# A change to a kernel

A Trainium2 kernel in Tile. Each change is traced through the code before it is run; then its result is given, and at the end why.

## The inputs

From the reference program:

~~~python
D_MODEL = 1024
BATCH = 1
SEQ = 2048
DEPTH = 1
DEC_BATCH = 8
DEC_SEQ = 16
PAST_LEN = 512
CHUNK = 64
HEAD_DIM = 64
N_FOX = 6
N_RWKV = 6
N_MEM = 4
W_FOX = N_FOX * HEAD_DIM
W_RWKV = N_RWKV * HEAD_DIM
W_MEM = N_MEM * HEAD_DIM
D_MIX = W_FOX + W_RWKV + W_MEM
N_MEM_TOK = 256
LORA_W = 32
LORA_A = 32
Q_BLOCK = 128
NORM_EPS = 1e-6
GN_EPS = 64e-5
FOX_COLS = 4 * W_FOX + N_FOX
RWKV_COLS = 4 * W_RWKV + LORA_W + LORA_A
MEM_COLS = 2 * W_MEM
N_IN = FOX_COLS + RWKV_COLS + MEM_COLS
kernel_name = "fox_rwkv7_memxattn_streaming_step"
_drawn_inputs = setup_inputs
def setup_inputs(seed: int = 0) -> dict:
    key = jax.random.key(seed)
    ks = iter(jax.random.split(key, 48))
    def nrm(shape, s=1.0):
        return s * jax.random.normal(next(ks), shape, jnp.float32)
    def gain(shape):
        return 1.0 + 0.05 * nrm(shape)
    return {
        "x_prompt": nrm((BATCH, SEQ, D_MODEL)),
        "x_sample": nrm((DEC_BATCH, DEC_SEQ, D_MODEL)),
        "mem_prompt": nrm((BATCH, N_MEM_TOK, D_MODEL)),
        "cache_fox_k": nrm((DEPTH, DEC_BATCH, PAST_LEN, N_FOX, HEAD_DIM)),
        "cache_fox_v": nrm((DEPTH, DEC_BATCH, PAST_LEN, N_FOX, HEAD_DIM)),
        "cache_fox_logf": jax.nn.log_sigmoid(2.0 + nrm((DEPTH, DEC_BATCH, PAST_LEN, N_FOX))),
        "cache_mem_k": nrm((DEPTH, DEC_BATCH, N_MEM_TOK, N_MEM, HEAD_DIM)),
        "cache_mem_v": nrm((DEPTH, DEC_BATCH, N_MEM_TOK, N_MEM, HEAD_DIM)),
        "state_rwkv": nrm((DEPTH, DEC_BATCH, N_RWKV, HEAD_DIM, HEAD_DIM), 0.3),
        "state_rwkv_shift": nrm((DEPTH, DEC_BATCH, 1, RWKV_COLS)),
        "norm_g": gain((DEPTH, D_MODEL)),
        "w_in": nrm((DEPTH, D_MODEL, N_IN), D_MODEL ** -0.5),
        "fox_q_g": gain((DEPTH, HEAD_DIM)),
        "fox_k_g": gain((DEPTH, HEAD_DIM)),
        "fox_b_f": 2.0 + 0.1 * nrm((DEPTH, N_FOX)),
        "rwkv_mu": jax.random.uniform(next(ks), (DEPTH, RWKV_COLS), jnp.float32, 0.1, 0.9),
        "rwkv_w0": -0.5 + 0.5 * nrm((DEPTH, W_RWKV)),
        "rwkv_w_up": nrm((DEPTH, LORA_W, W_RWKV), 0.3 * LORA_W ** -0.5),
        "rwkv_a0": 0.1 * nrm((DEPTH, W_RWKV)),
        "rwkv_a_up": nrm((DEPTH, LORA_A, W_RWKV), 0.5 * LORA_A ** -0.5),
        "rwkv_k_k": 0.85 + 0.05 * nrm((DEPTH, W_RWKV)),
        "rwkv_k_a": gain((DEPTH, W_RWKV)),
        "rwkv_r_k": 0.1 * nrm((DEPTH, W_RWKV)),
        "rwkv_gn_w": gain((DEPTH, W_RWKV)),
        "rwkv_gn_b": 0.01 * nrm((DEPTH, W_RWKV)),
        "mem_norm_g": gain((DEPTH, D_MODEL)),
        "w_mem_kv": nrm((DEPTH, D_MODEL, 2 * W_MEM), D_MODEL ** -0.5),
        "mem_q_g": gain((DEPTH, HEAD_DIM)),
        "mem_k_g": gain((DEPTH, HEAD_DIM)),
        "w_out": nrm((DEPTH, D_MIX, D_MODEL), D_MIX ** -0.5),
    }
def setup_inputs(seed=0):
    import zlib
    import numpy as np
    out = dict(_drawn_inputs(seed))
    spreads = {}
    factors = {'cache_fox_logf': 3.513,
     'fox_q_g': 21.475,
     'rwkv_k_k': 89.248,
     'rwkv_gn_w': 4.286,
     'rwkv_gn_b': 34.599,
     'mem_q_g': 21.369}
    for name, (base, spread) in spreads.items():
        noise = np.random.default_rng([zlib.crc32(name.encode()), seed]).standard_normal(out[name].shape)
        drawn = base * np.exp(spread * noise) if base else spread * noise
        out[name] = __import__('jax').numpy.asarray(drawn.astype(out[name].dtype))
    for name, factor in factors.items():
        out[name] = (out[name] * factor).astype(out[name].dtype)
    return out
~~~

## The kernel

This version passes the check below. Parts that the changes do not touch are left out, as marked.

~~~python
import collections
import math
from contextlib import ExitStack
import concourse.bass as bass
import concourse.tile as tile
from concourse import mybir
from concourse._compat import with_exitstack
F32 = mybir.dt.float32
F32R = mybir.dt.float32r
BF16 = mybir.dt.bfloat16
AF = mybir.ActivationFunctionType
ALU = mybir.AluOpType
AX = mybir.AxisListType
D = 1024
KC = 8
XKB = 8
VGP = 0
FIN = 1
MX = 0
OUT = 1
SAMP = ((0, 2), (1, 2), (2, 2))
# ... lines 22 to 28 stand in the diff
X0, X3, X1, X2 = 0.02, 0.35, 0.6, 0.8
CUT = ((0, 3, 5, 8), (0, 3, 5, 8), (0, 3, 5, 8), (0, 2, 4, 8))
TP = 2048
NT = 2176
NTT = 17
FQ, FK, FV, FG = 0, 384, 768, 1158
RW = 1542
LORA = RW + 1152
RG = RW + 1216
MQ, MG = 3142, 3398
EPS = 1e-6
GN_EPS = 64e-5
C0 = math.exp(-0.5)
NEG = -1.0e30
V_G, V_MG, V_MU, V_W0, V_A0, V_KK, V_KA, V_RK, V_GNW, V_GNB = 0, 8, 16, 29, 32, 35, 38, 41, 44, 47
NV = 50
@with_exitstack
def kernel_body(ctx: ExitStack, tc: tile.TileContext, I: dict, O: dict):
    nc = tc.nc
    V, S, G, PE, SY = nc.vector, nc.scalar, nc.gpsimd, nc.tensor, nc.sync
    VG = G if VGP else V
    def mm(out, lhsT, rhs, start=True, stop=True):
        PE.matmul(out, lhsT, rhs, start=start, stop=stop, skip_group_check=True)
    def tt(e, out, a, b, op):
        e.tensor_tensor(out=out, in0=a, in1=b, op=op)
    def stt(out, a, s, b, op0, op1):
        V.scalar_tensor_tensor(out=out, in0=a, scalar=s, in1=b, op0=op0, op1=op1)
    def ts(e, out, a, s1, s2, op0, op1):
        e.tensor_scalar(out=out, in0=a, scalar1=s1, scalar2=s2, op0=op0, op1=op1)
    def bc(ap, shape):
        while len(ap.shape) < len(shape):
            ap = ap.unsqueeze(len(ap.shape))
        return ap.to_broadcast(shape)
    M, A_, SUB, MAX = ALU.mult, ALU.add, ALU.subtract, ALU.max
    pools = _Pools(tc)
# ... lines 64 to 77 left out
    ident = ct("ident", [128, 128])
    SY.dma_start(ident, I["ident"])
    vec = ct("vec", [128, NV])
# ... lines 81 to 96 left out
    np_d = dt("np_d", [48, 512])
    def rsqrt_small(out, ssum, n, scale, eps):
        ts(V, out, ssum, scale, eps, M, A_)
        tt(G, out, out, mhalf[:, :n], ALU.pow)
    with ExitStack() as p1:
        c1 = pools(p1, "c1")
        def c1t(name, shape, dtype=F32):
            return c1.tile(shape, dtype, tag=name, name=name)
# ... lines 105 to 110 stand in the diff
        vh = c1t("vh", [128, 24])
        HW0, HA0, NKK, HKK, HKA, OHKA, GW5, GB5 = 0, 3, 6, 9, 12, 15, 18, 21
        for dst, src, s1, s2 in ((HW0, V_W0, 0.5, 0.0), (HA0, V_A0, 0.5, 0.0), (NKK, V_KK, -1.0, 0.0),
                                 (HKK, V_KK, 0.5, 0.0), (HKA, V_KA, 0.5, 0.0), (OHKA, V_KA, -0.5, 1.0),
                                 (GW5, V_GNW, 0.5, 0.0), (GB5, V_GNB, 0.5, 0.0)):
            ts(V, vh[:, dst:dst + 3], vec[:, src:src + 3], s1, s2, M, A_)
        WUP = c1t("WUP", [96, 2, 384], F32R)
        shp = c1t("shp", [128, 13, 8])
        SY.dma_start(shp, I["shiftT"])
        tt(V, shp, shp, bc(vec[:, V_MU:V_MU + 13], [128, 13, 8]), M)
        sho = c1t("sho", [128, 13, 9])
        carry = c1t("carry", [128, 13])
        V.memset(carry, 0.0)
        LW = c1t("LW", [96, 2, 640], F32R)
        ST = c1t("ST", [128, 3, 64])
        V.memset(ST, 0.0)
# ... lines 127 to 135 stand in the diff
        sm = pools(p1, "sm", bufs=2)
# ... lines 137 to 143 stand in the diff
        def wd_load(*parts, src="w_in"):
            where, n = [], 0
            for c0, w in parts:
                if where and where[-1][0] + where[-1][1] == c0:
                    where[-1][1] += w
                else:
                    where.append([c0, w, n])
                n += w
            key = (src, *parts)
            kept = split.get(key)
            if kept is None and src == "w_in":
# ... lines 155 to 174 left out
            out = pj.tile([128, 512], F32, tag="pj", name="pjd")
# ... lines 176 to 183 left out
        def prep_x(tok0, n, xtok, xT, gcol, tiles=None, between=lambda: None):
            nt = n // 128
# ... lines 186 to 191 left out
            for t0, t1 in ((0, 2), (2, 5)) if first else ((0, nt),):
                c0, c1 = 128 * t0, 128 * t1
                for t in range(t0, t1):
                    if first:
                        if t % 2 == 0:
                            two = rv.tile([128, 2, D], F32, tag="gm" if t < 4 else "su", name="xt", bufs=2 if t < 4 else 1)
                        xt = two[:, t % 2]
                    r0 = TP if t == 4 else tok0 + 128 * t
# ... lines 200 to 210 left out
                pb = pj.tile([128, 512], F32, tag="pj", name="pb")
# ... lines 212 to 216 left out
                for k in range(KC):
                    if not t0:
                        xk.append(tiles[k] if tiles else xs_.tile([128, 2, 640], F32R, tag="xk", name="xk", bufs=XKB))
# ... lines 220 to 226 left out
                            raw = rv.tile([128, 640], F32, tag=("bk", "bt")[k - 6], name="xraw")
# ... lines 228 to 264 left out
        def forget_cols(src, where):
# ... lines 266 to 268 left out
            pt = pj.tile([128, 512], F32, tag="pj", name="pf")
            for t in range(n // 128):
                PE.transpose(pt[:, 6 * t:6 * t + 6], sb[:, 128 * t:128 * t + 128], ident[64:70, 64:70])
            for a, m, r0 in where:
                t0, t1, nt = a // 128, r0 // 128, m // 128
                tt(V, fl[:, t1:t1 + nt, :], pt[:, 6 * t0:6 * (t0 + nt)].rearrange("p (t h) -> p t h", h=6),
                   bf_b.unsqueeze(1).to_broadcast([128, nt, 6]), A_)
        def lora_in(hl, xk, blocks, it, tok0):
            xs, xss = shifted(hl, 0, 64, 12, xk, blocks, it, "l", 6, tok0)
            for src, off, n in ((xs, 0, 512), (xss, 512, 128)):
                if src is None:
                    continue
                for j in range(2):
                    tmp = rw.tile([32, 512], F32, tag=("e1", "e3")[j], name="ltmp")[:, :n]
                    S.activation(tmp, src[32 * j:32 * j + 32, :n], AF.Identity if j else AF.Tanh)
                    hi = LW[0:32, j, off:off + n]
                    V.tensor_copy(hi, tmp)
# ... lines 286 to 297 stand in the diff
            col = lambda base: vh[:, base + p:base + p + 1]
            t_ = {}
            for nm in ("e1", "e2", "e3", "e5"):
# ... lines 301 to 306 stand in the diff
            za = ps.tile([128, 512], F32, tag="ra", name="za")
            mm(za[:, :n], WUP[:, 1, 128 * p:128 * (p + 1)], LW[:, 1, lo_:lo_ + n])
            S.activation(e3, za[:, :n], AF.Tanh, bias=col(HA0), scale=0.5)
            S.activation(e5, g, AF.Tanh, scale=0.5)
            gt = g
            stt(gt, e5, 1.0, g, A_, M)
            ts(V, e1, e1, 0.5, 0.5, M, A_)
            V.tensor_tensor_scan(e2, reset[:, 512:640] if sample else reset[:, 0:512], e1, 0.0, M, A_)
            wx = WX[0][:, :nseg * (seg + 1)].rearrange("p (s t) -> p s t", t=seg + 1)
            V.memset(wx[:, :, 0:1], 1.0)
            S.activation(wx[:, :, 1:seg + 1], seg3(e2), AF.Exp, scale=-C0)
            S.activation(iw, e2, AF.Exp, scale=C0)
# ... lines 319 to 358 stand in the diff
            S.copy(eh, e1)
            tt(G, el, e1, eh.bitcast(F32), SUB)
            mm(pbn[:, :n], bones, eh, stop=False)
            mm(pbn[:, :n], bones, el, start=False)
            bv = rv.tile([128, 512], F32, tag="bv", name="bv", bufs=2)[:, :n]
            stt(bv, pbn[:, :n], 0.5, v, M, M)
            nl = 8 * nch
            xd = rv.tile([128, 8, 32], F32, tag="xd", name="xd", bufs=2)
            G.memset(xd[:, :nch], 0.0)
            blk = lambda t, h: t[4 * nch * h:4 * nch * (h + 1), :].rearrange("(c b) (i t) -> b i c t", b=4, t=16)
            ld = dt("ld", [64, 256], bufs=2)
            for h in range(2):
                for b in range(4):
                    r0 = 64 * h + 16 * b
                    SY.dma_start(blk(ld, h)[b], gm[r0:r0 + 16, h, :nch, 16 * b:16 * b + 16])
# ... lines 374 to 376 left out
            for t in range(1, 15):
                w = tmp[:nl, :t * (15 - t)].rearrange("p (a b) -> p a b", b=15 - t)
                tt(V, w, bc(yt[:, 0:t, t:t + 1], [nl, t, 15 - t]),
                   yt[:, t:t + 1, t + 1:].to_broadcast([nl, t, 15 - t]), M)
                tt(V, yt[:, 0:t, t + 1:], yt[:, 0:t, t + 1:], w, A_)
            V.memset(yt.rearrange("p a b -> p (a b)")[:, 0:256:17], 1.0)
            ld2 = dt("ld2", [64, 256], bufs=2)
            SY.dma_start(ld2[:nl, :], yt.rearrange("p a b -> p (a b)"))
            for h in range(2):
# ... lines 386 to 393 stand in the diff
                    V.memset(xtb[64 * h:64 * h + 32, :nch, 32:64], 0.0)
            else:
                xt_ = rv.tile([128, 8, 32], F32, tag="x1", name="x1")
                g1 = rv.tile([128, 8, 32], F32, tag="g1", name="g1")
                V.transpose(xt_, xd)
                gp = pg.tile([128, 16, 32], F32, tag="gr", bufs=2, name="gw")
                for c in range(nch):
                    for q in range(4):
                        qq = slice(32 * q, 32 * q + 32)
                        mm(gp[qq, c, :], gm[qq, q // 2, c, 32 * (q % 2):32 * (q % 2) + 32], xt_[qq, c, :])
                S.copy(g1, gp[:, 0:8, :])
                for c in range(nch):
                    for q in range(4):
                        qq = slice(32 * q, 32 * q + 32)
                        mm(gp[qq, 8 + c, :], g1[qq, c, :], xd[qq, c, :])
                stt(xd[:, :, 16:32], gp[:, 8:16, 16:32], first16, xd[:, :, 16:32], M, A_)
                V.transpose(xt_, xd)
                gp = pg.tile([128, 16, 32], F32, tag="gr", bufs=2, name="gx")
                for c in range(nch):
                    for a in (0, 64):
                        mm(gp[a + 32:a + 64, c, :], gm[a:a + 32, a // 64, c, 32:64], xt_[a:a + 32, c, :])
                for a in (0, 64):
                    S.copy(g1[a + 32:a + 64], gp[a + 32:a + 64, 0:8, :])
                for c in range(nch):
                    for a in (0, 64):
                        mm(gp[a:a + 32, 8 + c, :], g1[a + 32:a + 64, c, :], xd[a + 32:a + 64, c, :])
                for a in (0, 64):
                    S.copy(xtb[a:a + 32, :, 32:64], gp[a:a + 32, 8:16, :])
# ... lines 422 to 430 stand in the diff
                        z = bk[:, c, a, :].rearrange("p (s t) -> p s t", t=16)
                        tt(G, z, z, bc(wc[:, 4 * c:4 * c + 4], [128, 4, 16]), M)
# ... lines 433 to 568 stand in the diff
                    pt = pg.tile([128, 512], F32, tag="gr", bufs=2, name="pst")
                    for s in range(4):
                        PE.transpose(pt[0:64, 128 * s:128 * s + 128], so[:, c, s, :], ident)
                    sst = rv.tile([64, 4, 2, 64], F32, tag="gm", name="sst", bufs=2)
                    S.copy(sst, pt[0:64, :].rearrange("p (s h k) -> p s h k", h=2, k=64))
                    for h in range(2):
                        SY.dma_start(O["rs_s"][4 * c:4 * c + 4, 2 * p + h].rearrange("s v k -> v s k"), sst[:, :, h, :])
        turned = []
        def after(*step):
# ... lines 578 to 580 left out
            if step:
                turned.append(step)
        GAIN = {"q": qg8[:, 0, :], "m": qg8[:, 1, :], "k": gains[:, 0, :], "K": gains[:, 1, :], "v": None, "V": None}
        def rows(ap, t0, nt):
# ... lines 585 to 592 left out
        def normed(o_, whats):
            nt, nh = o_.shape[1], o_.shape[2]
            sq = sm.tile([128, 8, 64], F32, tag="nsq", name="nsq", bufs=1)[:, :nt * nh]
# ... lines 596 to 607 left out
        def put(out, parts, t0):
            nt, n = out.shape[1], len(parts)
# ... lines 610 to 621 left out
        def columns(parts):
            base = {"q": FQ, "k": FK, "v": FV, "m": MQ, "K": 0, "V": 256}
# ... lines 624 to 628 left out
                out = pj.tile([128, 2, 256], F32, tag="pj", name="pjt")
# ... lines 630 to 642 left out
        def turn(sb, off, nb, part, tok0):
            pt = pj.tile([128, 512], F32, tag="pj", name="ptok")
            for t in range(nb // 128):
                PE.transpose(pt[:, 128 * t:128 * t + 128], sb[:, 128 * t:128 * t + 128], ident)
            for a, m, r0 in spans(tok0, off, nb):
                put(pt[:, a:a + m].rearrange("p (t c) -> p t c", c=128), [part], r0 // 128)
# ... lines 649 to 656 left out
        def pair(xk, blocks, tok0, *two):
            at = lambda w, c: {"f": FG, "g": MG, "m": MQ}[w] + c
            hl = wd_load(*((at(w, c), 128) for w, c in two))
            for j, (w, c) in enumerate(two):
                if w == "m":
                    narrow(hl, 128 * j, (w, c), xk, blocks, tok0)
                else:
                    gate(hl, 128 * j, (fg_d if w == "f" else mg_d)[c:c + 128], xk, blocks, tok0)
        def constants():
            for dst, a, b in ((qg8, "fox_q_g", "mem_q_g"), (gains, "fox_k_g", "mem_k_g")):
                SY.dma_start(dst[:, 0, :], I[a].partition_broadcast(128))
                SY.dma_start(dst[:, 1, :], I[b].partition_broadcast(128))
            ts(V, qg8, qg8, 0.125, None, M, ALU.bypass)
            mg, mG = (x.rearrange("p a b -> p (a b)") for x in (maskG, I["maskG"]))
            for dst, src in ((bones, I["bones"]), (mg, mG), (reset[:, 0:512], I["reset"][:, 0:512]),
                             (reset[:, 512:640], I["reset"][:, 512:640])):
# ... lines 673 to 678 stand in the diff
                raw = xs_.tile([128, 512], F32, tag="xraw", name="uraw", bufs=3)[0:32, 0:384]
                SY.dma_start(raw, I[n])
                S.copy(WUP[0:32, j, :], raw)
                S.copy(WUP[32:64, j, :], WUP[0:32, j, :].bitcast(F32))
                tt(V, WUP[64:96, j, :], raw, WUP[0:32, j, :].bitcast(F32), SUB)
        def forget():
            tri = sm.tile([128, 2, 128], F32, tag="nsq", name="tri", bufs=1)
            SY.dma_start(tri, I["tri"])
            tl = sm.tile([128, 512], F32, tag="gth", name="forget")
            lf, *w = (tl[:, 102 * j:102 * j + 102] for j in range(4))
            flf = fl.rearrange("p t h -> p (t h)")
            ts(V, w[0], flf, -1.0, None, M, ALU.bypass)
            tt(V, w[0], w[0], flf, MAX)
            S.activation(w[0], w[0], AF.Exp, scale=-1.0)
            ts(V, w[1], w[0], 1.0, 2.0, M, A_)
            V.reciprocal(w[1], w[1])
# ... lines 695 to 705 left out
            pc = ps.tile([128, 512], F32, tag="ra", name="pc")
# ... lines 707 to 717 left out
            pn = ps.tile([128, 512], F32, tag="ra", name="pn")
            PE.transpose(pn[0:96, 0:128], nck.rearrange("p h t -> p (h t)"), ident)
            nr = sm.tile([96, 128], F32, tag="w4", name="nr", bufs=1)
# ... lines 721 to 723 left out
        def memory_x():
            tiles = [rw.tile([128, 2, 256], F32R, tag=t_, name="xm") for t_ in ("e1", "e2", "e3", "e5", "xsk", "xsr")]
            tiles.append(rv.tile([128, 2, 256], F32R, tag="xsg", name="xm", bufs=2))
            tiles.append(rv.tile([128, 2, 256], F32R, tag="bv", name="xm", bufs=2))
            memx.extend(prep_x(0, 256, I["mem"], I["memT"], V_MG, tiles))
        def last_columns():
            V.memset(sho[64:128, 12, :], 0.0)
            for c0 in range(0, 13, 4):
                cn = min(4, 13 - c0)
                pt = ps.tile([128, 512], F32, tag="ra", name="psh")
# ... lines 734 to 742 left out
        def finish():
            if waiting:
                scanned.append(rwkv_scan(*rwkv_mid(*waiting.pop())))
# ... lines 746 to 748 left out
        for it in range(4):
            samp = it == 0
            tok0, n = 512 * it, 640 if samp else 512
# ... lines 752 to 759 left out
            nt, t0 = n // 128, 4 * it
# ... lines 761 to 765 left out
            for p in range(3):
# ... lines 767 to 772 left out
                waiting.append(rwkv_in(p, *(cols[x][0] for x in "krvg"), False, tok0))
                if samp:
                    scols.append([cols[x][1] for x in "krvg"])
                if (it, p) in SAMP:
# ... lines 777 to 779 left out
                    waiting.append(rwkv_in(q, *scols[q], True, TP))
# ... lines 781 to 798 left out
        pt = ps.tile([128, 512], F32, tag="ra", name="pst")
        for p in range(3):
            PE.transpose(pt[0:64, 128 * p:128 * p + 128], ST[:, p, :], ident)
        sst = rv.tile([64, 6, 64], F32, tag="gm", name="sstp", bufs=2)
        S.copy(sst, pt[0:64, 0:384].rearrange("p (h k) -> p h k", k=64))
        SY.dma_start(O["rs_p"].rearrange("h v k -> v h k"), sst)
    with ExitStack() as p2:
# ... lines 806 to 838 left out
        def split_keys(k1, k2, src, n):
            src = src[:, :n]
# ... lines 841 to 844 left out
        def turned_in(src, n):
            t_ = c2.tile([128, 4, 128], F32, tag="tok", name="tok", bufs=3)[:, :n // 128]
            SY.dma_start(t_, src.rearrange("(t p) c -> p t c", p=128))
            pt = qa.tile([128, 512], F32, tag="pt", bufs=PTB, name="pt")
# ... lines 849 to 860 left out
        def fox_keys(U, hp):
            cs = slice(128 * hp, 128 * hp + 128)
            U["K1"], U["K2"], U["vt"] = [], [], []
            def block(g0):
# ... lines 865 to 867 left out
                pt = turned_in(k_d[gs, cs], 512)
# ... lines 869 to 879 left out
        def mem_keys(U, hp):
            cs = slice(128 * hp, 128 * hp + 128)
            def step():
                m = big("Km", F32R)
                U["vt"] = [values_in(m[:, 1024:1540], mv_d[:, cs], 2)]
                pt = turned_in(mk_d[:, cs], 256)
# ... lines 886 to 891 left out
        def queries(U, q, qsrc, qb, hp, fox):
            s_ = "" if fox else "m"
            def load():
                pt = turned_in(qsrc, 512)
# ... lines 896 to 902 left out
                for h in range(2):
                    src = pt[64 * h:64 * h + 64]
# ... lines 905 to 908 left out
            def fox_max(h, t, c0, nk):
                n = min(512, nk - c0)
                pm = qb_.tile([128, 512], F32, tag="pm", name="pm", bufs=PMB)
# ... lines 912 to 920 left out
                pm = qb_.tile([128, 512], F32, tag="pm", name="pm", bufs=PMB)
# ... lines 922 to 932 left out
                pr = qa.tile([128, 512], F32, tag="pt", bufs=PTB, name="pr")
# ... lines 934 to 957 left out
                pS = qc.tile([128, 512], F32, tag="pS", name="pS", bufs=PSB)
# ... lines 959 to 1018 left out
                R["gt"] = lt.tile([128, 512], F32, tag="gt", name="gt", bufs=1)
# ... lines 1020 to 1045 left out
                pt = qa.tile([128, 512], F32, tag="pt", bufs=PTB, name="pt3")
# ... lines 1047 to 1067 left out
                pS = qb_.tile([128, 512], F32, tag="pm", name="pS3", bufs=PMB)
# ... lines 1069 to 1075 left out
                    pN = qb_.tile([128, 512], F32, tag="pm", name="pN3", bufs=PMB)
# ... lines 1077 to 1090 left out
            def turn(h):
                PT = R["PT"] = R["D"][:, 1280:1920].rearrange("p (a b) -> p a b", b=128)
                for g0 in range(0, nall // 128, 4):
                    gn = min(4, nall // 128 - g0)
                    pt = qa.tile([128, 512], F32, tag="pt", bufs=PTB, name="pt3b")
                    for t in range(gn):
                        PE.transpose(pt[:, 128 * t:128 * t + 128], R["sb"][:, 128 * (g0 + t):128 * (g0 + t) + 128], ident)
                    S.copy(PT[:, g0:g0 + gn, :], pt[:, :128 * gn].rearrange("p (a b) -> p a b", b=128))
            def values(h):
                rr = slice(64 * h, 64 * h + 64)
                po = qa.tile([128, 512], F32, tag="pt", bufs=PTB, name="po3")
# ... lines 1102 to 1148 left out
                py = qa.tile([128, 512], F32, tag="pt", bufs=PTB, name="py")
# ... lines 1150 to 1179 left out
                py = qa.tile([128, 512], F32, tag="pt", bufs=PTB, name="py")
# ... lines 1181 to 1222 left out
        at, mix = 0, []
        def spread(steps, a, b, kind):
            mix.extend((a + (b - a) * (i + .5) / len(steps), kind, i, f) for i, f in enumerate(steps))
# ... lines 1226 to 1228 left out
        for j, (_, main, nend) in enumerate(units):
# ... lines 1230 to 1257 left out
_WEIGHTS = (0.0, 0.15, 0.3, 0.45)
_STAY = (0, 2500)
_LOOSE = ("pt", "pj")
# ... lines 1261 to 1263 left out
    def __call__(self, ctx, name, bufs=1, space=None):
        pool = ctx.enter_context(self.tc.tile_pool(name=name, bufs=bufs, **({"space": space} if space else {})))
# ... lines 1266 to 1272 left out
    for _, k in dims[1:]:
# ... lines 1274 to 1278 left out
        at = [off]
        for st, k in dims:
# ... lines 1281 to 1317 left out
        space = lambda a: str(getattr(a.tensor, "_space", ""))
# ... lines 1319 to 1375 left out
    history, deps, tiles, tile = {}, [], [], {}
    for k, i in enumerate(ins):
        use, dep = _touched(i), {}
# ... lines 1379 to 1397 left out
    ins, eng, cost, deps, tiles, tile = prog
# ... lines 1399 to 1432 left out
    for p, (space, below) in pools.below.items():
# ... lines 1434 to 1440 left out
        self.shape, self.free, self.base, self.last, self.turned, self.cells = None, {}, 0, -1e9, -1e9, {}
# ... lines 1442 to 1454 left out
        s, _ = self.starts(c, ready)
# ... lines 1456 to 1469 left out
def _schedule(prog, runs, over, weight, stay, loose=(), rank=None):
    ins, eng, cost, deps, tiles, tile = prog
    nodes, node = runs
    count = len(nodes)
    of = [eng[m[0]] for m in nodes]
    before = [sorted({node[j] for k in m for j in deps[k]} - {x}) for x, m in enumerate(nodes)]
# ... lines 1476 to 1493 left out
    after = [sorted({q for n in used[x] for q in over.get(pool[n], ())}) for x in range(count)]
    pooled, below, at, own = {}, [0] * count, 0, [0] * count
# ... lines 1496 to 1518 left out
    array, held = _Array(), {"DVE": [], "Pool": []}
    ready, end, done, start = [0] * count, [0] * count, [False] * count, [0] * count
    released, alive, wire, base, order = {}, set(), 0, 0, []
# ... lines 1522 to 1540 left out
    while len(order) < count:
# ... lines 1542 to 1563 left out
        _, _, x, e, s, r = best
# ... lines 1565 to 1583 left out
        else:
            wait = 0
            if e == "DVE" and c.shares:
                wait = max([b - s for a, b, z in held["Pool"][-4:] if a < s < b and (c.two or z.reads)], default=0)
            elif e == "Pool":
                wait = max([b - s for a, b, z in held["DVE"][-4:] if a < s < b and (z.two or c.reads)], default=0)
            free[e], end[x] = s + wait + c.own, s + wait + c.time
            if e == "Pool" or c.shares and e == "DVE":
                held[e].append((s + wait, free[e], c))
# ... lines 1593 to 1609 left out
    over, runs = _overlaps(pools, prog[-1]), _visits(prog)
    _, _, start = min((_schedule(prog, runs, over, w, stay, _LOOSE) for w in _WEIGHTS for stay in _STAY),
                      key=lambda x: x[0])
    at = {}
# ... lines 1614 to 1623 left out
    nc.cur_bb.bb.instructions = out + sorted(part, key=lambda x: at[x.name])
# ... lines 1625 to 1674 left out
    it, tt = np.meshgrid(i % 64, i % 64, indexing="ij")
    causal = np.where(i[None, :] < 64, it < tt, it <= tt)
    same = it // 16 == tt // 16
# ... lines 1678 to 1708 left out
~~~

## The check

Each version is built for the chip and then run in the instruction-level simulator with its race detector on. The run must end, and the outputs must be finite and agree with the reference within bounds. A version can fail by a data race, a semaphore race, a deadlock, NaN or inf, wrong values, a read of memory that it has not written, or a refusal by the build. The simulator fills memory that was never written with NaN and refuses most reads of bytes that still belong to an earlier tile. Tile gives a tile its slot at its first write; tiles of one tag take their slots in the order in which the code first writes them, while other ready work may be reordered; a deadlock over slots is found when the kernel is built.

## Change 1, to the kernel above

~~~diff
--- before.py
+++ after.py
@@ -22,7 +22,7 @@
 PMB, PSB, PB, HB, LB, LAG, NKB, BIG, POB, PTB = 2, 2, 2, 5, 5, 3, 4, 7, 1, 3
 PL = "G"
 FILL = 0
-WRAW, WHL = 2, 5
+WRAW, WHL = 2, 4
 PART = 0.8
 XW = -1
 XH = 0.98
@@ -105,6 +105,7 @@
         maskG = c1t("maskG", [128, 2, 128], BF16)
         reset = c1t("reset", [128, 640], BF16)
         bones = c1t("bones", [128, 128], F32R)
+        centre = c1t("centre", [128, 128])
         seqm = c1t("seqm", [128, 4])
         omu = c1t("omu", [128, 13])
         ts(V, omu, vec[:, V_MU:V_MU + 13], -1.0, 1.0, M, A_)
@@ -127,9 +128,7 @@
         AR0 = [c1t(f"AR0_{j}", [128, 2, 512]) for j in range(2)]
         WX = [c1t(f"WX_{j}", [128, 8 * 65]) for j in range(1)]
         XT = [c1t(f"XT_{j}", [128, 8, 64]) for j in range(2)]
-        sv = [c1t(f"sv_{j}", [128, 2, 8]) for j in range(2)]
         for j in range(2):
-            V.memset(sv[j], 1.0)
             G.memset(XT[j], 0.0)
         first16 = c1t("first16", [128, 1])
         rv = pools(p1, "rv")
@@ -137,7 +136,7 @@
         rw = pools(p1, "rw")
         xs_ = pools(p1, "xs")
         ws = pools(p1, "ws", bufs=WHL)
-        pj = pools(p1, "pj", bufs=4, space=bass.MemoryType.PSUM)
+        pj = pools(p1, "pj", bufs=3, space=bass.MemoryType.PSUM)
         pg = pools(p1, "pg", bufs=2, space=bass.MemoryType.PSUM)
         ps = pools(p1, "ps", space=bass.MemoryType.PSUM)
         split = {}
@@ -286,12 +285,27 @@
                     V.tensor_copy(LW[64:96, j, off:off + n], hi.bitcast(F32))
                     tt(V, LW[32:64, j, off:off + n], tmp, hi.bitcast(F32), SUB)
         state = {"n": 0}
-        blocks8 = [(h, i, j) for h in range(2) for i in range(2) for j in range(2)]
+        quarters = [(0, 0), (1, 1), (0, 1), (1, 0)]
+        def at(h, a=0):
+            return slice(64 * (h ^ a), 64 * (h ^ a) + 64)
+        def per_head(sq, nt):
+            pss = ps.tile([128, 512], F32, tag="ra", name="pss")
+            for t in range(nt):
+                mm(pss[:, 2 * t:2 * t + 2], sq[:, 128 * t:128 * t + 128], bones[:, 0:128:64].bitcast(F32))
+            r = sm.tile([128, 8], F32, tag="inv", name="inv")[:, :2 * nt]
+            V.tensor_copy(r, pss[:, :2 * nt])
+            return r
+        def spread(r, nt, pool, tag):
+            out = pool.tile([128, 512], F32, tag=tag, name="spr")
+            for t in range(nt):
+                for h in range(2):
+                    mm(out[at(h), 128 * t:128 * t + 128], r[:, 2 * t + h:2 * t + h + 1].to_broadcast([128, 64]), ident)
+            return out[:, :128 * nt]
         def rwkv_in(p, k, r, v, g, sample, tok0):
             n, seg, nseg, nch = (128, 16, 8, 2) if sample else (512, 64, 8, 8)
             j = state["n"] % 2
             state["n"] += 1
-            ar, xtb, svt = AR0[j], XT[j], sv[j]
+            ar, xtb, nt = AR0[j], XT[j], n // 128
             lo_ = 512 if sample else 0
             seg3 = lambda ap: ap.rearrange("p (s t) -> p s t", t=seg)
             ch3 = lambda ap: ap.rearrange("p (c t) -> p c t", t=64)
@@ -301,6 +315,10 @@
                 t_[nm] = rw.tile([128, 512], F32, tag=nm, name=nm)[:, :n]
             e1, e2, e3, e5 = (t_[x] for x in ("e1", "e2", "e3", "e5"))
             iw = e2
+            S.activation(ar[:, 1, :n], k, AF.Square, scale=vec[:, V_KK + p:V_KK + p + 1])
+            inv = per_head(ar[:, 1, :n], nt)
+            V.tensor_scalar_max(inv, inv, 1e-24)
+            V.reciprocal(inv, inv)
             zw = ps.tile([128, 512], F32, tag="ra", name="zw")
             mm(zw[:, :n], WUP[:, 0, 128 * p:128 * (p + 1)], LW[:, 0, lo_:lo_ + n])
             S.activation(e1, zw[:, :n], AF.Tanh, bias=col(HW0), scale=0.5)
@@ -319,40 +337,26 @@
             wc = sm.tile([128, 8], F32, tag="wc", name="wc")
             V.tensor_copy(wc, wx[:, :, seg])
             stt(seg3(ar[:, 0, :n]), seg3(k), col(NKK), wx[:, :, 0:seg], M, M)
+            tt(V, ar[:, 0, :n], ar[:, 0, :n], spread(inv, nt, ps, "ra"), M)
             tt(V, seg3(ar[:, 1, :n]), seg3(r), wx[:, :, 1:seg + 1], M)
             ts(G, e5, e3, col(HKA), col(OHKA), M, A_)
             tt(G, e5, k, e5, M)
             stt(e3, e3, 1.0, iw, A_, M)
             bk = rv.tile([128, 8, 2, 64], F32, tag="bk", name="bk")
-            for h in range(2):
-                rr = slice(64 * h, 64 * h + 64)
-                stt(bk[rr, :nch, h, :], ch3(k[rr]), vh[rr, HKK + p:HKK + p + 1], ch3(e3[rr]), M, M)
-            for h in range(2):
-                rr = slice(64 * h, 64 * h + 64)
-                tt(V, bk[rr, :nch, 1 - h, :], ch3(e5[rr]), ch3(iw[rr]), M)
+            stt(bk[:, :nch, 0, :], ch3(k), vh[:, HKK + p:HKK + p + 1], ch3(e3), M, M)
+            tt(V, bk[:, :nch, 1, :], ch3(e5), ch3(iw), M)
             tt(G, e1, r, e5, M)
             S.activation(e1, e1, AF.Identity, scale=vec[:, V_RK + p:V_RK + p + 1])
-            S.activation(e3, k, AF.Square, scale=vec[:, V_KK + p:V_KK + p + 1])
-            pss = ps.tile([128, 512], F32, tag="ra", name="pss")
-            for c in range(nch):
-                mm(pss[0:64, 2 * c:2 * c + 2], e3[:, 64 * c:64 * c + 64], bones[:, 0:128:64].bitcast(F32))
-            for h in range(2):
-                rr = slice(64 * h, 64 * h + 64)
-                V.tensor_scalar_max(svt[rr, h, :nch], pss[0:64, h:2 * nch:2], 1e-24)
-                V.reciprocal(svt[rr, h, :nch], svt[rr, h, :nch])
             gm = rv.tile([128, 2, 8, 128], F32, tag="gm", name="gm", bufs=2)
             for c0 in range(0, nch, 4):
                 cn = min(4, nch - c0)
                 gp = [pg.tile([128, 4, 128], F32, tag="gr", bufs=2, name=f"gr{h}") for h in range(2)]
                 for c in range(c0, c0 + cn):
-                    for h in range(2):
-                        rr = slice(64 * h, 64 * h + 64)
-                        mm(gp[h][:, c - c0, :], bk[rr, c, :, :].rearrange("p a b -> p (a b)"),
-                           ar[rr, :, 64 * c:64 * c + 64])
-                for c in range(c0, c0 + cn):
-                    for h in range(2):
-                        stt(gm[:, h, c, :], gp[h][:, c - c0, :], svt[:, h, c:c + 1], maskG[:, 1 if sample else 0, :],
-                            M, M)
+                    for h, a in quarters:
+                        mm(gp[h][at(h, a), c - c0, :], bk[at(h), c, a, :], ar[at(h), :, 64 * c:64 * c + 64])
+                for h in range(2):
+                    tt(V, gm[:, h, c0:c0 + cn, :], gp[h][:, :cn, :],
+                       maskG[:, 1 if sample else 0, :].unsqueeze(1).to_broadcast([128, cn, 128]), M)
             pbn = ps.tile([128, 512], F32, tag="ra", name="pbn")
             eh = rw.tile([128, 512], F32R, tag="e2", name="eh")[:, :n]
             el = rw.tile([128, 512], F32R, tag="e3", name="el")[:, :n]
@@ -386,8 +390,8 @@
                 for b in range(4):
                     r0 = 64 * h + 16 * b
                     SY.dma_start(xd[r0:r0 + 16, :nch, 16 * (b % 2):16 * (b % 2) + 16], blk(ld2, h)[b])
-            return p, sample, n, nch, tok0, ar, xtb, xd, gm, wc, gt, bv, bk, svt, v
-        def rwkv_mid(p, sample, n, nch, tok0, ar, xtb, xd, gm, wc, gt, bv, bk, svt, v):
+            return p, sample, n, nch, tok0, ar, xtb, xd, gm, wc, gt, bv, bk, v
+        def rwkv_mid(p, sample, n, nch, tok0, ar, xtb, xd, gm, wc, gt, bv, bk, v):
             ch3 = lambda ap: ap.rearrange("p (c t) -> p c t", t=64)
             if sample:
                 for h in range(2):
@@ -422,9 +426,9 @@
             for q in range(4):
                 qq = slice(32 * q, 32 * q + 32)
                 S.copy(xtb[qq, :nch, 32 * (q % 2):32 * (q % 2) + 32], xd[qq, :nch, :])
-            for h in range(2):
-                rr = slice(64 * h, 64 * h + 64)
-                V.tensor_copy(gm[rr, h, :nch, 0:64], ch3(ar[rr, 0, :n]))
+            if sample:
+                for h in range(2):
+                    V.tensor_copy(gm[at(h), h, :nch, 0:64], ch3(ar[at(h), 0, :n]))
             for a in range(2):
                 if sample:
                     for c in range(nch):
@@ -433,136 +437,137 @@
                 else:
                     tt(G, bk[:, :, a, :], bk[:, :, a, :], bc(wc, [128, 8, 64]), M)
             bt = rv.tile([128, 8, 2, 64], F32, tag="bt", name="bt")
+            two = rv.tile([128, 2, 1024], F32, tag="su", name="su")
             if sample:
-                sS = rv.tile([128, 2176], F32, tag="su", name="sS")
-                y1 = sS[:, 2048:2176].rearrange("p (c v) -> p c v", v=64)
-                um_so, sS = (sS[:, 1024 * j:1024 * j + 1024].rearrange("p (c h s v) -> p c h s v", c=2, h=2, s=4)
-                             for j in (1, 0))
-                sU = rv.tile([128, 2, 2, 64], F32, tag="x1", name="sU")
+                sS, um_so = (two[:, j].rearrange("p (c h s v) -> p c h s v", c=2, h=2, s=4) for j in range(2))
+                uv = rv.tile([128, 2, 2, 64], F32, tag="x1", name="sU")
                 for h in range(2):
                     for c in range(2):
                         SY.dma_start(sS[64 * h:64 * h + 64, c, h, :, :],
                                      I["stateT"][4 * c:4 * c + 4, 2 * p + h].rearrange("s k v -> k s v"))
             else:
-                su = rv.tile([128, 9, 2, 2, 64], F32, tag="su", name="su")
+                uv = two[:, 0].rearrange("p (h c v) -> p h c v", h=2, v=64)
+                zr = two[:, 1].rearrange("p (c a v) -> p c a v", a=2, v=64)
+            turn = lambda to, src, h: mm(to, src, ident[at(h), at(h)])
+            pv = pg.tile([128, 8, 64], F32, tag="gr", bufs=2, name="pvt")
+            for c in range(nch):
+                for h in range(2):
+                    turn(pv[at(h, 1), c, :], v[at(h), 64 * c:64 * c + 64], h)
+            for h in range(2):
+                S.copy(uv[at(h, 1), h], pv[at(h, 1), :nch])
+                if sample:
+                    S.copy(sS[at(h, 1), :, h], uv[at(h, 1), h].unsqueeze(2).to_broadcast([64, 2, 4, 64]))
+            if not sample:
+                pm = pg.tile([128, 8, 64], F32, tag="gr", bufs=2, name="pmv")
+                for c in range(nch):
+                    for h in range(2):
+                        mm(pm[at(h), c, :], gm[at(h, 1), h, c, 0:64], uv[at(h, 1), h, c, :])
+                V.tensor_copy(zr[:, :, 1, :], pm)
+                pa = pg.tile([128, 8, 64], F32, tag="gr", bufs=2, name="pat")
+                for c in range(nch):
+                    for h in range(2):
+                        turn(pa[at(h), c, :], ar[at(h), 0, 64 * c:64 * c + 64], h)
+                S.copy(zr[:, :, 0, :], pa)
             for c0 in range(0, nch, 4):
                 cn = min(4, nch - c0)
-                pt = pg.tile([128, 512], F32, tag="gr", bufs=2, name="pbt")
+                pt = pg.tile([128, 4, 2, 64], F32, tag="gr", bufs=2, name="pbt")
                 for c in range(cn):
-                    PE.transpose(pt[:, 128 * c:128 * c + 128], bk[:, c0 + c, :, :].rearrange("p a b -> p (a b)"), ident)
-                tt(V, bt[:, c0:c0 + cn], pt[:, :128 * cn].rearrange("p (c h d) -> p c h d", h=2, d=64),
-                   bc(svt[:, :, c0:c0 + cn].rearrange("p h c -> p c h"), [128, cn, 2, 64]), M)
-            v3 = ch3(v)
-            for h, i, j in blocks8:
-                r0 = 64 - 64 * h + 32 * j
-                dst = (sU[:, :, h] if sample else su[:, 0:8, h, 0])[r0:r0 + 32, :, 32 * i:32 * i + 32]
-                V.transpose(dst, v3[64 * h + 32 * i:64 * h + 32 * i + 32, :, 32 * j:32 * j + 32])
-            for h in range(2):
-                rr = slice(64 - 64 * h, 128 - 64 * h)
-                if sample:
-                    S.copy(sS[rr, :, h, :, :], sU[rr, :, h, :].unsqueeze(2).to_broadcast([64, 2, 4, 64]))
-                else:
-                    S.copy(su[rr, 0:8, h, 1, :], su[rr, 0:8, h, 0, :])
+                    for h, a in quarters:
+                        turn(pt[at(h, a), c, h, :], bk[at(h), c0 + c, a, :], h)
+                S.copy(bt[:, c0:c0 + cn], pt[:, :cn])
             if sample:
-                return p, sample, n, nch, tok0, ar, xtb, gm, bt, wc, gt, bv, (sS, sU, um_so, y1)
-            return p, sample, n, nch, tok0, ar, xtb, gm, bt, wc, gt, bv, su
+                return p, sample, n, nch, tok0, ar, xtb, gm, bt, wc, gt, bv, (sS, uv, um_so)
+            return p, sample, n, nch, tok0, ar, xtb, gm, bt, wc, gt, bv, (uv, zr)
         def rwkv_scan(p, sample, n, nch, tok0, ar, xtb, gm, bt, wc, gt, bv, su):
-            col = lambda base: vh[:, base + p:base + p + 1]
-            ns = 4 if sample else 1
+            ch3 = lambda ap: ap.rearrange("p (c t) -> p c t", t=64)
             if sample:
-                sS, sU, um_so, y1 = su
-            else:
-                for h in range(2):
-                    rr = slice(64 * h, 64 * h + 64)
-                    V.tensor_copy(su[rr, 0, h, 0, :], ST[rr, p, :])
-            if sample:
+                sS, uv, um_so = su
                 um, so = um_so[:, 0], um_so[:, 1]
-                m4 = lambda: seqm.unsqueeze(2).to_broadcast([128, 4, 64])
-                def pick(dst, src):
+                py = ps.tile([128, 8, 64], F32, tag="sc", bufs=2, name="sy")
+                m4 = seqm.unsqueeze(2).to_broadcast([128, 4, 64])
+                for c in range(nch):
+                    sc = ps.tile([128, 8, 64], F32, tag="sc", bufs=2, name="sc")
+                    pp_, pS = (sc[:, a:a + 4, :].rearrange("p a b -> p (a b)") for a in (0, 4))
+                    for h in range(2):
+                        mm(pp_[at(h)], gm[:, h, c, 0:64], sS[:, c, h])
+                    pb = sm.tile([128, 64], F32, tag="pb", name="pb_")
                     w = sm.tile([128, 4, 64], F32, tag="w4", name="w4", bufs=1)
-                    tt(V, w, src, m4(), M)
-                    V.tensor_reduce(out=dst, in_=w.rearrange("p s v -> p v s"), op=A_, axis=AX.X)
-            ys = [y1] if sample else []
-            for c in range(nch):
-                if sample or c % 4 == 0:
-                    sc = ps.tile([128, 8, 64], F32, tag="sc", name="sc")
-                pp_, pS = sc[:, 0:4, :].rearrange("p a b -> p (a b)"), (sc[:, 4:8, :] if sample else sc[:, 2:4, :]).rearrange("p a b -> p (a b)")
-                py = sc[:, 1 if sample else 4 + c % 4, :]
-                for h in range(2):
-                    rr = slice(64 * h, 64 * h + 64)
-                    mm(pp_[rr, :64 * ns], gm[:, h, c, 0:64],
-                       sS[:, c, h, :, :] if sample else su[:, c, h, 0, :])
-                pb = sm.tile([128, 64], F32, tag="pb", name="pb_")
-                if sample:
-                    pick(pb, pp_[:, :256].rearrange("p (s v) -> p s v", v=64))
-                else:
-                    V.tensor_copy(pb, pp_[:, :64])
-                for h in range(2):
-                    rr = slice(64 * h, 64 * h + 64)
-                    pu = sc[:, 0 if sample else 1, :]
-                    mm(pu[rr, :64], xtb[rr, c, :], pb[rr])
-                    (V.tensor_copy if h else S.copy)(sU[rr, c, h, :] if sample else su[rr, c, h, 1, :], pu[rr, :64])
-                uv = (lambda h: sU[:, c, h, :]) if sample else (lambda h: su[:, c, h, 1, :])
-                if sample:
+                    tt(V, w, pp_.rearrange("p (s v) -> p s v", v=64), m4, M)
+                    V.tensor_reduce(out=pb, in_=w.rearrange("p s v -> p v s"), op=A_, axis=AX.X)
+                    pu = sc[:, 0, :]
                     for h in range(2):
-                        tt(V, um[:, h], sU[:, c, h, :].unsqueeze(1).to_broadcast([128, 4, 64]), m4(), M)
-                for h in range(2):
-                    rr = slice(64 * h, 64 * h + 64)
-                    mm(pS[rr, :64 * ns], bt[:, c, h, :], um[:, h] if sample else uv(h))
-                for h in range(2):
-                    rr = slice(64 * h, 64 * h + 64)
-                    if sample:
+                        mm(pu[at(h)], xtb[at(h), c, :], pb[at(h)])
+                    for h in range(2):
+                        (V.tensor_copy if h else S.copy)(uv[at(h), h, c, :], pu[at(h)])
+                    for h in range(2):
+                        tt(V, um[:, h], uv[:, h, c, :].unsqueeze(1).to_broadcast([128, 4, 64]), m4, M)
+                    for h in range(2):
+                        mm(pS[at(h)], bt[:, c, h, :], um[:, h])
+                    for h in range(2):
+                        rr = at(h)
                         w = sm.tile([128, 4, 64], F32, tag="w4", name="w4b", bufs=1)
                         tt(V, w[rr], sS[rr, c, h, :, :], bc(wc[rr, 4 * c:4 * c + 4], [64, 4, 64]), M)
-                        tt(V, so[rr, c], w[rr], pS[rr, :256].rearrange("p (s v) -> p s v", v=64), A_)
-                    else:
-                        dst = ST[rr, p, :] if c == nch - 1 else su[rr, c + 1, h, 0, :]
-                        stt(dst, su[rr, c, h, 0, :], wc[rr, c:c + 1], pS[rr, :64], M, A_)
-                if sample:
-                    p1_ = pg.tile([128, 512], F32, tag="gr", bufs=2, name="pY1")
+                        tt(V, so[rr, c], w[rr], pS[rr].rearrange("p (s v) -> p s v", v=64), A_)
                     for h in range(2):
-                        rr = slice(64 * h, 64 * h + 64)
-                        mm(p1_[rr, :256], ar[rr, 1, 64 * c:64 * c + 64], sS[rr, c, h, :, :])
-                    pick(y1[:, c, :], p1_[:, :256].rearrange("p (s v) -> p s v", v=64))
+                        mm(py[at(h), c, :], uv[:, h, c, :], gm[:, h, c, 64:128])
+                    for h in range(2):
+                        for s in range(4):
+                            mm(py[at(h), c, 16 * s:16 * s + 16], sS[at(h), c, h, s, :],
+                               ar[at(h), 1, 64 * c + 16 * s:64 * c + 16 * s + 16], start=False)
+                return p, sample, n, nch, tok0, gt, bv, py, so
+            uv, zr = su
+            za = rv.tile([128, 8, 64], F32, tag="za", name="za")
+            for c0 in range(0, 8, 4):
+                pz = pg.tile([128, 4, 2, 64], F32, tag="gr", bufs=2, name="pz")
+                for c in range(4):
+                    for h in range(2):
+                        mm(pz[at(h), c], xtb[at(h), c0 + c, :], zr[at(h), c0 + c])
+                S.copy(za[:, c0:c0 + 4], pz[:, :, 0, :])
+                for h in range(2):
+                    (V.tensor_copy if h else S.copy)(uv[at(h), h, c0:c0 + 4], pz[at(h), :, 1, :])
+            tr = rv.tile([128, 2, 8, 64], F32, tag="tr", name="tr")
+            for a in range(2):
+                pz = pg.tile([128, 8, 64], F32, tag="gr", bufs=2, name="pa")
+                for c in range(8):
+                    for h in range(2):
+                        mm(pz[at(h), c, :], za[at(h), c, :], gm[at(h), h, c, 64:128] if a else bt[at(h), c, h, :])
+                if a:
+                    tt(V, tr[:, 1], pz, ch3(ar[:, 1, :n]), A_)
                 else:
-                    for h in range(2):
-                        rr = slice(64 * h, 64 * h + 64)
-                        mm(py[rr], ar[rr, 1, 64 * c:64 * c + 64], su[rr, c, h, 0, :], stop=False)
+                    S.copy(tr[:, 0], pz)
+            pS = ps.tile([128, 8, 64], F32, tag="sc", bufs=2, name="sc")
+            for c in range(8):
                 for h in range(2):
-                    mm(py[64 * h:64 * h + 64], gm[:, h, c, 64:128], uv(h), start=sample)
-                if sample:
-                    tt(V, y1[:, c, :], y1[:, c, :], py, A_)
-                elif c % 4 == 3:
-                    ysb = sm.tile([128, 4, 64], F32, tag="ysb", name="ysb")
-                    S.copy(ysb, sc[:, 4:8, :])
-                    ys.append(ysb)
-            for c0 in range(0, nch, 4):
-                cn = min(4, nch - c0)
-                ysb = ys[c0 // 4]
-                st = sm.tile([128, 2, 4], F32, tag="st", name="st")[:, :, :cn]
-                V.tensor_reduce(out=st[:, 0, :], in_=ysb, op=A_, axis=AX.X)
-                ts(V, st[:, 0, :], st[:, 0, :], 1.0 / 64, None, M, ALU.bypass)
-                tt(V, ysb, ysb, bc(st[:, 0, :], [128, cn, 64]), SUB)
-                ysq = sm.tile([128, 4, 64], F32, tag="w4", name="ysq", bufs=1)[:, :cn]
-                S.activation(ysq, ysb, AF.Square)
-                V.tensor_reduce(out=st[:, 1, :], in_=ysq, op=A_, axis=AX.X)
-                rsqrt_small(st[:, 1, :], st[:, 1, :], cn, 1.0 / 64, GN_EPS)
-                tt(V, ysb, ysb, bc(st[:, 1, :], [128, cn, 64]), M)
-                ys[c0 // 4] = ysb
-            if sample:
-                return p, sample, n, nch, tok0, gt, bv, ys, so
-            return p, sample, n, nch, tok0, gt, bv, ys, None
-        def rwkv_out(p, sample, n, nch, tok0, gt, bv, ys, so):
-            col = lambda base: vh[:, base + p:base + p + 1]
-            yd = rv.tile([128, 512], F32, tag="bt", name="yd")[:, :n].rearrange("p (c t) -> p c t", t=64)
-            for c0 in range(0, nch, 4):
-                cn = min(4, nch - c0)
-                for h, i, j in blocks8:
-                    V.transpose(yd[64 * h + 32 * j:64 * h + 32 * j + 32, c0:c0 + cn, 32 * i:32 * i + 32],
-                                ys[c0 // 4][64 * h + 32 * i:64 * h + 32 * i + 32, :, 32 * j:32 * j + 32])
-            yd = yd.rearrange("p c t -> p (c t)")
-            stt(bv, yd, col(GW5), bv, M, A_)
-            stt(bv, bv, col(GB5), gt, A_, M)
+                    mm(pS[at(h), c, :], bt[:, c, h, :], uv[:, h, c, :])
+            py = ps.tile([128, 8, 64], F32, tag="sc", bufs=2, name="sy")
+            for c in range(8):
+                for h in range(2):
+                    mm(py[at(h), c, :], uv[:, h, c, :], gm[:, h, c, 64:128])
+            st = rv.tile([128, 7, 64], F32, tag="st", name="st")
+            cur = ST[:, p, :]
+            for c in range(8):
+                for h in range(2):
+                    mm(pS[at(h), c, :], tr[at(h), 0, c, :], cur[at(h)], start=False)
+                for h in range(2):
+                    mm(py[at(h), c, :], cur[at(h)], tr[at(h), 1, c, :], start=False)
+                dst = st[:, c, :] if c < 7 else ST[:, p, :]
+                stt(dst, cur, wc[:, c:c + 1], pS[:, c, :], M, A_)
+                cur = dst
+            return p, sample, n, nch, tok0, gt, bv, py, None
+        def rwkv_out(p, sample, n, nch, tok0, gt, bv, py, so):
+            nt = n // 128
+            two = rv.tile([128, 2, 512], F32, tag="bt", name="yd")
+            ysb, sq = two[:, 0, :n], two[:, 1, :n]
+            S.copy(ysb, py.rearrange("p c t -> p (c t)")[:, :n])
+            yc = pg.tile([128, 512], F32, tag="gr", bufs=2, name="yc")[:, :n]
+            mm(yc, centre, ysb)
+            S.activation(sq, yc, AF.Square)
+            S.copy(ysb, yc)
+            r = per_head(sq, nt)
+            rsqrt_small(r, r, 2 * nt, 1.0 / 64, GN_EPS)
+            stt(ysb, ysb, vh[:, GW5 + p:GW5 + p + 1], spread(r, nt, ps, "ra"), M, M)
+            stt(bv, bv, vh[:, GB5 + p:GB5 + p + 1], ysb, A_, A_)
+            tt(V, bv, bv, gt, M)
             SY.dma_start(o_d[384 + 128 * p:384 + 128 * (p + 1), tok0:tok0 + n], bv)
             if sample:
                 for c in range(2):
@@ -673,6 +678,7 @@
                 raw = xs_.tile([128, 512], F32, tag="xraw", name="craw", bufs=3)[:, :src.shape[1]]
                 SY.dma_start(raw, src)
                 S.copy(dst, raw)
+            stt(centre, bones.bitcast(F32), -1.0 / 64, ident, M, A_)
             SY.dma_start(seqm, I["seqm"])
             SY.dma_start(first16, I["first16"])
             for j, n in enumerate(("w_up", "a_up")):
~~~

### Trace

1. Hunks in order.
- `WHL` 5→4: pool `ws` has `bufs=4`.
- New `centre` [128,128] fp32 in `c1`; `sv` and its memsets go.
- `pj` 4→3 banks.
- `quarters`, `at`, `per_head`, `spread` are new (PSUM tag `ra`, SBUF tag `inv`); `blocks8` goes.
- `rwkv_in`: `inv` computed early through `ar[:, 1]`; `ar[:, 0]` scaled by it; `bk` no longer swapped per head; `gp` written in quarters.
- `rwkv_mid`: `two` (tag `su`), transposes by `turn` matmuls into `pv`, `pa`, `pt`, and the product of `gm` and `uv` into `pm` (all tag `gr`).
- `rwkv_scan`: tag `sc` gets `bufs=2`; new tags `za`, `tr`, `st`; `pS` and `py` filled first, accumulated later.
- `rwkv_out`: group norm through `centre`, `per_head`, `spread`.
- `constants`: writes `centre`.

2. PSUM banks. Before: `pj` 4, `gr` 2, `ra` 1, `sc` 1 = 8. After: 3+2+1+2 = 8. Each [128,8,64] fp32 tile is 2048 bytes, one bank. It fits.

3. SBUF, bytes per partition. Added: `za` 2048, `tr` 4096, `st` 1792, `centre` 512, `inv` 2×32 = 8512. Freed: `su` 9216→8192 (1024), `ysb` 2×1024, `sv` 128, the old `st` of `sm` 2×32, and one `ws` slot whose shape is left out. The total cannot be formed.

4. Slots of `sc`, non-sample. `pS` is written first, then `py`. Both live through the `c` loop, and `py` lives until `S.copy(ysb, py...)` in `rwkv_out`. The next scan's `pS` takes the slot that the old `pS` freed after `c=7`. Its `py` needs the old `py` released. That copy waits for tag `bt` (`yd`), one slot, shared with `bt` of `rwkv_mid`. If the next `rwkv_mid` were traced before this `rwkv_out`, the new `bt` would be held until the next scan's `pS` matmuls, which need only the freed slot. `yd` then proceeds and `py` frees. `za`, `tr` and `su` add no cycle there. Where `rwkv_out` is called is left out.

5. Slots of `sc`, sample. Written order: `sc` (c=0), then `py` (first write late in c=0), then `sc` (c=1). The third needs the first released, which happens after the `so[rr, 0]` adds, and those do not depend on c=1. If an older `py` still holds a slot, the sample `py` can take the slot that c=0's `sc` frees, and c=1's `sc` waits for that `rwkv_out`. That in turn waits on `bt`, which the sample scan holds until c=1, and c=1's `sc` is ordered after `py`. This would be a cycle only if `rwkv_out` of the earlier unit is traced after the later scan. The order is in the omitted lines, so no finding rests on it.

6. Written-bits of `pS`. The fill loop `mm(pS[at(h), c, :], bt[:, c, h, :], uv[:, h, c, :])` has `start=True` for every c. The Trainium skill, "PSUM — Partial Sum Buffer", states that such a matmul clears the bits of the whole 2 KiB bank on the quadrants it writes. It then sets only its own columns. It also states that a matmul without the flag overwrites where the bit is clear. For h=0 (partitions 0–63):
- c=0 clears the bank and sets columns 0–63.
- c=1 clears again and sets 64–127.
- c=4 leaves only 256–319 set.
- c=7 leaves only 448–511 set.

h=1 behaves the same on partitions 64–127.

7. The accumulate loop. `mm(pS[at(h), c, :], tr[at(h), 0, c, :], cur[at(h)], start=False)` at c=0 writes columns 0–63. Are its bits set? All eight fills are traced before it on the same tile. In that order the bits are clear for c=0..6, so the product overwrites the term `bt`ᵀ·`uv` instead of adding. Only c=7 accumulates. `stt(dst, cur, wc[:, c:c + 1], pS[:, c, :], M, A_)` then forms the state without the input term. With `ST` memset to 0 at `it=0`, `st[:, 0..6]` are all zero, and `ST` receives only chunk 7's term. `rs_p` is finite and wrong.

8. Could an order rescue it? The kernel has its own scheduler, whose dependency rules are mostly left out. Only a strict fill/accumulate interleave per c would be right. `cur` at c≥1 arrives after a VectorE round trip, while every fill is ready once `uv` is complete. `py`'s accumulate at c also needs `cur`. The passing code opened `py` with `stop=False` and closed it before the next chunk's start. The new code leaves eight accumulations unfinished in one bank, and `skip_group_check=True` switches off the group check.

9. `py`, non-sample. The pattern repeats. Eight `start=True` fills leave only c=7 set. `mm(py[at(h), c, :], cur[at(h)], tr[at(h), 1, c, :], start=False)` overwrites the within-chunk term for c=0..6. Seven eighths of the prompt's RWKV output lose their main term. At `it=0` those columns are exactly zero. `rsqrt_small` adds `GN_EPS`, so the result stays finite.

10. `py`, sample. At c=0 the fill sets columns 0–63, and the four `start=False` matmuls add on 16-column pieces. At c=1 the fill clears the bank, sets 64–127, and adds follow. Chunk 0 is finished by then and its data stay. This path accumulates correctly.

11. Row tiles in one bank. `turn(pv[at(h, 1), c, :], v[at(h), ...], h)` writes one bank from row tile 0 into partitions 64–127 and from row tile 64 into partitions 0–63. These are different quadrants. In `pt`, the quarters (0,0) and (1,1) both write partitions 0–63 of one bank from row tiles 0 and 64. The PSUM page reports a collision for two row tiles on one bank × quadrant. This is a possible bank conflict. The passing code already has `gp[a:a + 32, 8 + c]` from rows `a+32` beside `gp[a + 32:a + 64, c]`, but those are separated by a copy, so they do not settle it. The `_Array` model in the scheduler may handle this; its lines are left out. `gp[h]` quarters: each tile is written from one row tile only.

12. First writes. `uv[at(h,1), h]` comes from `pv`, and `uv[at(h), h]` from `pz` before the K=128 reads in `pS`. `zr` gets both halves. `sS` gets its halves from DMA and copy. `gp[h]` gets both halves through a=0,1. `centre` is written in `constants` after `bones`. `inv[:, :2*nt]` comes from `pss`. `ar[:, 1]` is overwritten with `r` only after `per_head` has read it. No unwritten read appears.

13. Operands. Each VectorE instruction has at most one PSUM input: `spread(...)`, `gp[h]`, `pz`, `pS`. `S.copy(uv[at(h,1), h], pv[at(h,1), :nch])` keeps its partitions. `spread` uses a step-0 stationary operand, `to_broadcast([128, 64])`; the Trainium skill does not say whether that is refused. `mm(yc, centre, ysb)` has N=512, one bank. In `rwkv_out`, ScalarE alone reads `yc`, and `ra` passes from `pss` to `spr` after `r` is copied out. `WHL=4` and `pj=3` rest on omitted lines.

14. Weighing. The overwritten accumulations of steps 7 and 9 follow from the printed order and from the written-bits that the simulator follows, and they give finite wrong values. Possible earlier stops are the `pt` row-tile conflict, a slot cycle, SBUF space and the broadcast operand, none of which is shown. The forecast is a run that ends with wrong values.

Verdict before the run: it gives wrong values (chance of passing: 7 in 100).

### Result

The version failed with a data race.

~~~text
PsumBankConflict: PSUM bank conflict (core 0): PE WRITE(pbt_1532) and the earlier PE WRITE(pbt_1532) both use PSUM bank 3, partitions 0-31, and nothing orders them: the earlier instruction is PE instruction #878 and engine PE is only synchronized with PE instructions through #856. PSUM collision: two Tensor Engine matmuls from different row tiles (stationary operands at SBUF partitions 0 and 64, tiling mode 64x64) write the same PSUM bank quadrant (partitions 0-63 and 0-63) without ordering. The PE array runs different row tiles of one tiling mode concurrently; on trn2 this is NRT error 1004 (PSUM_COLLISION) at 4 or more fp32 columns per matmul and silently wrong sums at 1-2 columns.
Prior Instruction I-1533 :  PE Matmult wait:S[DVE_49]>=164 out=[dt.float32@pbt_1532_set:[[512, 64], [1, 64]]] in=[dt.float32@ident_68_set:[[128, 64], [1, 64]], dt.float32@bk_735_set:[[1024, 64], [1, 64]]] start_tensor_calc=True stop_tensor_calc=True tile_size=(64, 64) tile_position=(0, 0) 
Current Instruction I-1534 :  PE Matmult out=[dt.float32@pbt_1532_set+64:[[512, 64], [1, 64]]] in=[dt.float32@ident_68_set+8256:[[128, 64], [1, 64]], dt.float32@bk_735_set+65600:[[1024, 64], [1, 64]]] start_tensor_calc=True stop_tensor_calc=True tile_size=(64, 64) tile_position=(64, 0) 
~~~

## Trying a fix

Step 11 found this fault: `I-1533` and `I-1534` are quarters (0,0) and (1,1) of `pbt_1532`, row tiles 0 and 64 in bank 3. One `pt` per head supplies one row tile per bank. The `start` edits mend the cleared bits of steps 7 and 9.

~~~diff
--- before.py
+++ after.py
@@ -469,11 +469,10 @@
                         turn(pa[at(h), c, :], ar[at(h), 0, 64 * c:64 * c + 64], h)
                 S.copy(zr[:, :, 0, :], pa)
-            for c0 in range(0, nch, 4):
-                cn = min(4, nch - c0)
-                pt = pg.tile([128, 4, 2, 64], F32, tag="gr", bufs=2, name="pbt")
-                for c in range(cn):
-                    for h, a in quarters:
-                        turn(pt[at(h, a), c, h, :], bk[at(h), c0 + c, a, :], h)
-                S.copy(bt[:, c0:c0 + cn], pt[:, :cn])
+            for h in range(2):
+                pt = pg.tile([128, 8, 64], F32, tag="gr", bufs=2, name="pbt")
+                for c in range(nch):
+                    for a in range(2):
+                        turn(pt[at(h, a), c, :], bk[at(h), c, a, :], h)
+                S.copy(bt[:, :nch, h, :], pt[:, :nch])
             if sample:
                 return p, sample, n, nch, tok0, ar, xtb, gm, bt, wc, gt, bv, (sS, uv, um_so)
@@ -510,5 +509,5 @@
                         tt(V, so[rr, c], w[rr], pS[rr].rearrange("p (s v) -> p s v", v=64), A_)
                     for h in range(2):
-                        mm(py[at(h), c, :], uv[:, h, c, :], gm[:, h, c, 64:128])
+                        mm(py[at(h), c, :], uv[:, h, c, :], gm[:, h, c, 64:128], start=c == 0)
                     for h in range(2):
                         for s in range(4):
@@ -539,9 +538,9 @@
             for c in range(8):
                 for h in range(2):
-                    mm(pS[at(h), c, :], bt[:, c, h, :], uv[:, h, c, :])
+                    mm(pS[at(h), c, :], bt[:, c, h, :], uv[:, h, c, :], start=c == 0)
             py = ps.tile([128, 8, 64], F32, tag="sc", bufs=2, name="sy")
             for c in range(8):
                 for h in range(2):
-                    mm(py[at(h), c, :], uv[:, h, c, :], gm[:, h, c, 64:128])
+                    mm(py[at(h), c, :], uv[:, h, c, :], gm[:, h, c, 64:128], start=c == 0)
             st = rv.tile([128, 7, 64], F32, tag="st", name="st")
             cur = ST[:, p, :]
~~~

Each `pt` now takes one row tile, and the copy stands between heads. Each is 8*64*4 = 2048 bytes, one bank; the prompt still uses two such tiles, the sample two instead of one. With the bits cleared only at `c == 0`, later fills overwrite and the state products add. The chief risk is the left-out scheduler placing a later fill before the clearing one; other hidden numeric faults remain possible. A pass is more likely than not. Chance of passing: 72 in 100.

The patched version passed the check.

The run confirms that the race is gone and that the outputs agree; the patched version was not run on a chip. The patch cures the fault and keeps the change's layout. The forecast's "the copy stands between heads" holds only for the order of the code: with `bufs=2` the second head's tile need not wait for the first's copy, and what separates the two row tiles is that each has its own bank. Of the three `start` edits, the sample's mends nothing in steps 7 and 9, and none was tested alone.

## Why change 1 failed

The deciding rule, from the Trainium skill, "PSUM — Partial Sum Buffer": different row tiles of one tiling mode may not write one bank quadrant at once, and software must order them. Disjoint columns do not help. Before the change, `PE.transpose` took all 128 partitions of `bk`, so each write was one full-height row tile. A chip would be harmed: that page measured an error from 4 fp32 columns per matmul, and these have 64.

The trace in hindsight. Step 11 named the exact pair, then softened it: "This is a possible bank conflict", and "The `_Array` model in the scheduler may handle this". Nothing printed supported that hope: `quarters` begins `(0, 0), (1, 1)`, so the two matmuls are traced one after the other into one tile, with no copy or wait between them. Queue order alone does not separate row tiles. The new `gp[h]`, one tile per row tile, showed the safe form beside it.

Step 14 then ranked this below the wrong values and counted it among stops "none of which is shown", although the race report stops the run before outputs are compared. Steps 6, 7 and 9 hold by the PSUM page's written-bit rule, but no run shows that fault alone: the patched version mended both at once. Step 11's example from the passing code also has several row tiles in `gp[a + 32:a + 64, c, :]`; there each writes its own quadrant.

To carry over. When a change packs small matmuls into one PSUM tile, list for each the start partition of the stationary operand and the output partitions; two row tiles of one tiling mode on one bank quadrant with nothing ordering them is a conflict that the race detector reports, before any output is compared.
